# Two-layer transformer trunk with paged attention, convolution, pooling and memory cross-attention

A Trainium2 kernel in raw Bass, and a series of changes to it. Each change is traced through the code, then its result is given.

Every engine runs its own stream of a `Fori` loop over `DEPTH` = 2 layers. Weight units are loaded into two slots of `raw`, the scalar engine copies them to `w_hi`, the vector engine subtracts to get `w_lo`, and the PE multiplies with both. Products and transposes, other than those sent to the fixed banks of `M`, go by turns to `G`, two pairs of two 2 KiB PSUM banks chosen by `t % 2`: the PE counts finished turns on `acc_ready`, the vector engine counts consumed turns on `acc_free`, and `take` waits until the turn two earlier has been freed. For cached keys the PE transposes a batch (of the memory keys, half a batch) into a pair. The scalar engine's `key_half` copies bank 0 into `att_kt` or `mem_kt` and counts `kt_half`, the vector engine copies bank 1 and frees the turn, and from batch 2 of a layer on `score_done` tells both when a key slot may be rewritten.

## The inputs

The reference program's inputs, by name, type and shape:

~~~text
x_prompt: float32 [1, 256, 1024]
x_sample: float32 [8, 4, 1024]
cache_att_k: float32 [2, 20, 128, 4, 128]
cache_att_v: float32 [2, 20, 128, 4, 128]
cache_mem_k: float32 [2, 8, 256, 4, 256]
cache_mem_v: float32 [2, 8, 256, 4, 256]
state_pool: float32 [2, 8, 15, 256]
state_conv: float32 [2, 8, 30, 256]
page_table: int32 [8, 2]
mem_prompt: float32 [1, 256, 1024]
ln_ffn1: float32 [2, 1024]
w_ffn1_in: float32 [2, 1024, 5632]
w_ffn1_out: float32 [2, 2816, 1024]
ln_mix: float32 [2, 1024]
w_in: float32 [2, 1024, 2304]
pool_w: float32 [2, 4, 64, 64]
pool_scale: float32 [2, 256]
conv_dw_w: float32 [2, 31, 256]
conv_dw_b: float32 [2, 256]
conv_ln_g: float32 [2, 256]
conv_ln_b: float32 [2, 256]
conv_pw_w: float32 [2, 256, 256]
conv_pw_b: float32 [2, 256]
att_q_norm: float32 [2, 128]
att_k_norm: float32 [2, 128]
w_out: float32 [2, 1024, 1024]
ln_cross: float32 [2, 1024]
ln_mem: float32 [2, 1024]
w_cq: float32 [2, 1024, 1024]
w_ckv: float32 [2, 1024, 2048]
cq_norm: float32 [2, 256]
ck_norm: float32 [2, 256]
w_co: float32 [2, 1024, 1024]
ln_ffn2: float32 [2, 1024]
w_ffn2_in: float32 [2, 1024, 5632]
w_ffn2_out: float32 [2, 2816, 1024]
~~~

## The kernel

This version passes the check below. Parts that the changes do not touch are left out, as marked.

~~~python
from contextlib import ExitStack
import numpy as np
import concourse.bass as bass
from concourse import mybir
F32 = mybir.dt.float32
F32R = mybir.dt.float32r
I32 = mybir.dt.int32
ACT = mybir.ActivationFunctionType
ALU = mybir.AluOpType
AX = mybir.AxisListType
P = 128
D_MODEL, SEQ, DEPTH, SAMPLES, NEW, PAST, PAGE = 1024, 256, 2, 8, 4, 256, 128
TS = SAMPLES * NEW
T = SEQ + TS
KD = D_MODEL // P
D_FF = ((8 * D_MODEL // 3 + 127) // 128) * 128
KF = D_FF // P
POOL_W, CONV_W, HEADS, DH = 256, 256, 4, 128
ATT_W = HEADS * DH
WINDOWS = (2, 4, 8, 16)
PBUF, CONV_K = max(WINDOWS) - 1, 31
CBUF = CONV_K - 1
N_MEM, MDH = 256, 256
PAGES = PAST // PAGE
ROPE_DIM, THETA = DH // 4, 500000.0
EPS = 1e-6
MASKED = -1e30
PX = PBUF + SEQ + SAMPLES * (PBUF + NEW)
CX = CBUF + SEQ + SAMPLES * (CBUF + NEW)
ROWS = SAMPLES * HEADS * NEW
COLS = {}
# ... lines 32 to 35 left out
N_CONST = _at
PROWS = {}
# ... lines 38 to 43 left out
N_PROWS = _at
CX_ORDER = []
for _n in range(4):
    CX_ORDER += ["ckv"] + ["cq_stat"] * 2 * (_n == 0) + ["mem_k"] * 4
CX_ORDER += ["ckv", "ckv", "mkt", "mkt", "ckv", "cx_s", "cx_s", "ckv", "cx_pt", "cx_pt", "cx_o", "cx_o"]
UNITS, TURNS = {}, {}
_u = _t = 0
for _name, _nu, _nt in (("f1in", KF, KF), ("f1out", 12, 4), ("state_in", 0, 1), ("win", 9, 9), ("qk_stat", 0, 4),
                        ("rope", 0, 4), ("pool", 0, 1), ("state_out", 0, 1), ("tok", 0, 3), ("att_k", 0, SAMPLES),
                        ("att_s", 0, 2), ("att_pt", 0, 2), ("att_o", 0, 2), ("pw", 0, 1), ("wout", 4, 4),
                        ("cq", 4, 4), ("ckv", 8, 0), *((_n, 0, 1) for _n in CX_ORDER), ("co", 4, 4), ("f2in", KF, KF),
                        ("f2out", 12, 4)):
    if _nu:
# ... lines 57 to 60 left out
N_UNITS = _u
RING_UNITS = N_UNITS + N_UNITS % 2
N_TURNS = _t
assert N_TURNS % 2 == 0
UNIT = 2048
OUT_PARTS = (8, 8, KF - 16)
def shape_constants():
    c = np.zeros((P, N_CONST), np.float32)
    def put(name, a):
        c[:a.shape[0], COLS[name][0]:COLS[name][0] + a.shape[1]] = a
# ... lines 71 to 90 left out
def trunk_kernel(nc, a, o):
    with ExitStack() as ctx:
        cursor = [nc.sbuf_base + (-nc.sbuf_base) % 64]
        def at(name, shape, dt, offset):
            return nc.alloc_sbuf_tensor_at(name, [P, *shape], dt, offset=offset)
        def region(n_elems):
            start = cursor[0]
            cursor[0] += 4 * n_elems
            cursor[0] += (-cursor[0]) % 32
            return start
        def sb(name, shape, dt=F32):
            return at(name, shape, dt, region(int(np.prod(shape))))
# ... lines 103 to 160 left out
        def az(name, shape):
            start = zpos[0]
            zpos[0] += (4 * int(np.prod(shape)) + 31) // 32 * 32
            assert zpos[0] <= arena + 8 * KF * T, name
            return at(name, shape, F32, start)
# ... lines 166 to 185 left out
        G = ctx.enter_context(nc.psum_tensor("pairs", [P, 2, 2, 512], F32))
        M = ctx.enter_context(nc.psum_tensor("fixed", [P, 4, 512], F32))
        SCORES, STAT, TP, NEWS = 0, 1, 2, 3
        def sem(name):
            return ctx.enter_context(nc.semaphore(name))
        raw_landed = [sem(f"raw_landed{i}") for i in range(2)]
        hi_ready, lo_ready, unit_used = sem("hi_ready"), sem("lo_ready"), sem("unit_used")
        acc_ready, acc_free = sem("acc_ready"), sem("acc_free")
        const_landed, rows_landed, pages_landed = sem("const_landed"), sem("rows_landed"), sem("pages_landed")
        mem_landed, x_landed = sem("mem_landed"), sem("x_landed")
# ... lines 196 to 204 left out
        kv_landed = [sem(f"kv_landed{i}") for i in range(2)]
        v_used, kt_half, score_done = sem("v_used"), sem("kt_half"), sem("score_done")
        s_copied, s_scored, s_bias, s_exp, s_probs, s_turned, s_probs_t = (
            sem(n) for n in ("s_copied", "s_scored", "s_bias", "s_exp", "s_probs", "s_turned", "s_probs_t"))
# ... lines 209 to 217 left out
        def cc(name, parts=P):
            return const[0:parts, COLS[name][0]:COLS[name][1]]
        ident = cc("ident")
        def par(name, k=0):
            r = PROWS[name][0] + k
            return prm[:, r:r + 1]
        def ap(t, offset, dims, parts=P, part0=0):
            full = t[part0:part0 + parts]
            return bass.AP(tensor=full.tensor, offset=full.offset + offset, ap=[[full.ap[0][0], parts], *dims])
        sm = lambda i, n=1: small[:, i:i + n]
        eps = sm(0)
        def pool_diff(c):
            return pool_d[:, c, :]
        def normalise_probs(dve, L, exp_sem, exp_value, tile, parts, done):
            dve.wait_ge(exp_sem, exp_value)
            dve.reciprocal(sm(48, 8), sm(24, 8))
            dve.drain()
            for h in range(HEADS):
                for c, s in enumerate(parts):
                    dve.tensor_scalar(tile[:, h, s], tile[:, h, s], sm(48 + 2 * h + c), None, ALU.mult).then_inc(done, 1)
        def raw_value(L, i, u):
            per_layer = RING_UNITS // 2 - (u % 2) * (RING_UNITS - N_UNITS)
            return 32 * (L * per_layer + i + u // 2 + 1)
        def half_value(L, i, u, half):
            return L * (2 * RING_UNITS) + i * 4 + (2 * u + half + 1)
        def half_inc(u, half):
            return 1 + (2 * (RING_UNITS - N_UNITS) if (u == N_UNITS - 1 and half) else 0)
        def turn_value(L, i, t):
            return L * N_TURNS + i * 2 + (t + 1)
        def passed(L, i, t):
            return turn_value(L, i, t) + 2
        def release(u):
# ... lines 250 to 252 left out
            for name in UNITS:
                nu = {"f1out": 12, "f2out": 12}.get(name)
                if nu and UNITS[name] <= prev < UNITS[name] + nu:
# ... lines 256 to 258 left out
                    return "turn", TURNS[name][m]
            name = [n for n in UNITS if UNITS[n] <= prev and (n.startswith("f") or n in ("win", "wout", "cq", "ckv", "co"))][-1]
            return "turn", TURNS[name][prev - UNITS[name]]
        def chunks_of(u):
            for f in ("f1out", "f2out"):
                if UNITS[f] <= u < UNITS[f] + 12:
                    return OUT_PARTS[(u - UNITS[f]) % 3]
            return 8
        block = ctx.enter_context(nc.Block())
        @block.sync
        def _(sp):
# ... lines 270 to 274 left out
            def load(L, i, u, src, nk=8, gates=False):
                sp.wait_ge(lo_ready, half_value(L, i, u, 1))
                sp.sem_inc(sp_passed, 1)
                dst = raw[:, u % 2, 0:nk * 256]
                if gates:
                    dst = dst.rearrange("p (k g c) -> p k g c", g=2, c=P)
                    for g in range(2):
                        sp.dma_start(dst[:, :, g, :], src[:, :, g, :]).then_inc(raw_landed[u % 2], 16)
                else:
                    sp.dma_start(dst.rearrange("p (k c) -> p k c", c=256), src).then_inc(raw_landed[u % 2], 32)
            def ffn_in(L, name, w):
                v = w.rearrange("l (k p) (g m c) -> l m p k g c", p=P, g=2, c=P)
                with sp.Fori(0, KF // 2) as i:
                    for j in range(2):
                        load(L, i, UNITS[name] + j, v[L, i * 2 + j], gates=True)
            def ffn_out(L, name, w):
                v = w.rearrange("l (k p) (m c) -> l m p k c", p=P, c=256)
                for m in range(4):
                    for n, nk in enumerate(OUT_PARTS):
                        load(L, 0, UNITS[name] + 3 * m + n, v[L, m, :, 8 * n:8 * n + nk, :], nk)
            def square(L, name, w, order):
                v = w.rearrange("l (k p) (m c) -> l m p k c", p=P, c=256)
                for n, m in enumerate(order):
                    load(L, 0, UNITS[name] + n, v[L, m])
            with sp.Fori(0, DEPTH) as L:
# ... lines 300 to 302 left out
                square(L, "wout", a["w_out"], range(4))
                square(L, "cq", a["w_cq"], range(4))
                square(L, "ckv", a["w_ckv"], range(8))
                square(L, "co", a["w_co"], range(4))
                ffn_in(L, "f2in", a["w_ffn2_in"])
# ... lines 308 to 313 left out
        def _(pool):
# ... lines 315 to 329 left out
            def page(L, n, cache):
                if n >= SAMPLES + 2:
                    pool.wait_ge(v_used, L * (2 * SAMPLES) + n - SAMPLES - 1)
                elif n >= 2:
                    pool.wait_ge(acc_ready, passed(L, 0, TURNS["att_k"][n - 2]))
                pool.sem_inc(pool_passed, 1)
                for c in range(PAGES):
                    i = (n % SAMPLES) * PAGES + c
                    which = pool.value_load(pages[0:1, i:i + 1], min_val=0, max_val=cache.shape[1] - 1)
                    pool.dma_start(att_kv[:, n % 2, c, :], cache[L, bass.ds(which, 1), :, :, :].rearrange("o p h d -> p (o h d)")
                                   ).then_inc(kv_landed[n % 2], 16)
            with pool.Fori(0, DEPTH) as L:
# ... lines 342 to 351 left out
                for n in range(SAMPLES, 2 * SAMPLES):
                    page(L, n, a["cache_att_v"])
                pool.wait_ge(acc_free, passed(L, 0, TURNS["tok"][2]))
                for name, tile in (("att_k", k_tok), ("att_v", v_tok)):
                    pool.dma_start(o["p_" + name][L].rearrange("o (c p) h d -> p (o c) (h d)", p=P), tile[:, 0:2, :]).then_inc(out_landed, 16)
# ... lines 357 to 364 left out
                for n in range(2 * SAMPLES):
                    cache = a["cache_mem_k"] if n < SAMPLES else a["cache_mem_v"]
                    if 2 <= n < SAMPLES + 2:
                        pool.wait_ge(acc_ready, passed(L, 0, TURNS["mem_k"][2 * (n - 2) + 1]))
                    else:
                        before = SAMPLES - 1 if n < 2 else n - 2
# ... lines 371 to 374 left out
                pool.wait_ge(mk_ready, L * 8 + 8)
                pool.wait_ge(acc_free, passed(L, 0, TURNS["ckv"][7]))
                pool.dma_start(o["p_mem_k"][L, 0].rearrange("(c p) h d -> p c (h d)", p=P), mk[:, :, :]).then_inc(out_landed, 16)
                pool.dma_start(o["p_mem_v"][L, 0].rearrange("(c p) h d -> p c (h d)", p=P), mv[:, :, :]).then_inc(out_landed, 16)
# ... lines 379 to 381 left out
        def kv_value(L, n):
            per_layer = 16 * (SAMPLES * PAGES + SAMPLES)
            done = n // 2 + 1
            att = min(done, SAMPLES)
            return L * per_layer + 16 * (att * PAGES + (done - att))
        @block.scalar
        def _(act):
            def copy(out, in_):
                return act.activation(out, in_, ACT.Copy)
            def split(L, i, u, base=0):
                n = chunks_of(u) * 128
                act.wait_ge(raw_landed[u % 2], raw_value(L, i, u))
                kind, n_before = release(u)
                if kind == "turn":
                    act.wait_ge(acc_ready, passed(L, i, n_before))
                else:
                    act.wait_ge(unit_used, L * 16 + n_before + 1)
                for half in range(2):
                    s = slice(half * n, half * n + n)
                    copy(w_hi[:, u % 2, s], raw[:, u % 2, s]).then_inc(hi_ready, half_inc(u, half))
            def norm(L, n):
                for k in range(KD):
                    if n == 0:
                        act.wait_ge(acc_free, passed(L, 0, -1))
                    else:
                        act.wait_ge(acc_free, passed(L, 0, TURNS[("", "f1out", "wout", "co")[n]][k // 2]))
                    act.activation(squares[:, k, :], x[:, k, :], ACT.Square).then_inc(sq_ready, 1)
                act.wait_ge(stat_ready, L * 4 + n + 1)
                act.activation(norm_r[:, :], M[:, STAT, 0:T], ACT.Sqrt, bias=eps, scale=1.0 / D_MODEL).then_inc(root_ready, 1)
            def ffn(L, first, fin, fout):
                n0 = 0 if fin == "f1in" else KF
                u0, t0 = UNITS[fin], TURNS[fin][0]
                with act.Fori(0, KF // 2) as i:
                    for j in range(2):
                        split(L, i, u0 + j + 1)
                        act.wait_ge(acc_ready, passed(L, i, t0 + j))
                        act.activation(silu[:, (t0 + j) % 2, :], G[:, (t0 + j) % 2, 0, 0:T], ACT.Silu).then_inc(silu_ready, 1)
                u0 = UNITS[fout]
# ... lines 420 to 430 left out
            with act.Fori(0, DEPTH) as L:
# ... lines 432 to 435 left out
                for n in range(9):
                    split(L, 0, UNITS["win"] + n + 1)
                    if n == 1:
                        act.wait_ge(acc_ready, passed(L, 0, TURNS["win"][1]))
                        act.activation(conv_gate[:, :, :], G[:, (TURNS["win"][1]) % 2, :, 0:T], ACT.Sigmoid).then_inc(gate_ready, 1)
                act.wait_ge(acc_ready, passed(L, 0, TURNS["win"][8]))
                for j in range(4):
                    act.wait_ge(acc_free, passed(L, 0, TURNS["win"][3 + j]))
                    act.activation(squares[:, 2 * j:2 * j + 2, :], z[:, 2 * j:2 * j + 2, :], ACT.Square).then_inc(zsq_ready, 1)
                for j in range(4):
                    t = TURNS["qk_stat"][j]
                    act.wait_ge(acc_ready, passed(L, 0, t))
                    if j >= 2:
                        act.wait_ge(z_normed, L * 4 + j - 1)
                    act.activation(rq[:, j % 2, :, :], G[:, t % 2, :, 0:T], ACT.Sqrt, bias=eps, scale=1.0 / DH).then_inc(rq_ready, 1)
                def key_half(L, t, n, out):
                    act.wait_ge(acc_ready, passed(L, 0, t))
                    copy(out, G[:, t % 2, 0, :]).then_inc(kt_half, 1)
                for b in range(SAMPLES):
                    if b >= 2:
                        act.wait_ge(score_done, L * 17 + b - 1)
                    key_half(L, TURNS["att_k"][b], b, att_kt[:, b % 2, 0:2, :].rearrange("p h c -> p (h c)"))
                for h in range(HEADS):
                    act.wait_ge(p_bias, L * 2 + 1)
                    for c, s in ((0, slice(0, 128)), (1, slice(128, 384))):
                        act.activation(probs[:, h, s], probs[:, h, s], ACT.Exp, bias=sm(16 + 2 * h + c), scale=DH ** -0.5,
                                       accum_out=sm(24 + 2 * h + c)).then_inc(p_exp, 1)
                act.wait_ge(s_bias, L * 2 + 1)
                act.activation(sprobs[:, :], sprobs[:, :], ACT.Exp, bias=sm(5), scale=DH ** -0.5, accum_out=sm(6)).then_inc(s_exp, 1)
                act.wait_ge(ln_centred, L + 1)
                act.activation(conv_sq[:, :, :], conv_acc[:, :, :], ACT.Square).then_inc(ln_sq, 1)
                act.wait_ge(ln_var, L + 1)
                act.activation(norm_r[:, :], M[:, STAT, 0:T], ACT.Sqrt, bias=eps, scale=1.0 / CONV_W).then_inc(ln_root, 1)
                act.wait_ge(ln_out, L + 1)
                act.activation(conv_act[:, :, :], conv_acc[:, :, :], ACT.Silu).then_inc(conv_silu, 1)
                for n in range(4):
                    split(L, 0, UNITS["wout"] + n + 1)
                norm(L, 2)
                for n in range(4):
                    split(L, 0, UNITS["cq"] + n + 1)
                act.wait_ge(acc_ready, passed(L, 0, TURNS["cq"][3]))
                for j in range(4):
                    act.wait_ge(acc_free, passed(L, 0, TURNS["cq"][j]))
                    act.activation(squares[:, 2 * j:2 * j + 2, :], z[:, 2 * j:2 * j + 2, :], ACT.Square).then_inc(zsq_ready, 1)
                for n in range(4):
                    t = TURNS["ckv"][n]
                    split(L, 0, UNITS["ckv"] + n + 1)
                    for c in range(2):
                        act.wait_ge(acc_ready, passed(L, 0, t))
                        act.activation(G[:, t % 2, c, 256:512], G[:, t % 2, c, 0:MDH], ACT.Square,
                                       accum_out=sm(32 + 4 * c + n)).then_inc(mk_sq, 1)
                    if n == 0:
                        for j in range(2):
                            t = TURNS["cq_stat"][j]
                            act.wait_ge(acc_ready, passed(L, 0, t))
                            act.activation(rq[:, j % 2, :, :], G[:, t % 2, :, 0:T], ACT.Sqrt, bias=eps, scale=1.0 / MDH).then_inc(rq_ready, 1)
                    for b in (2 * n, 2 * n + 1):
                        for half in range(2):
                            if b >= 2 and half == 0:
                                act.wait_ge(score_done, L * 17 + SAMPLES + 1 + b - 1)
                            key_half(L, TURNS["mem_k"][2 * b + half], b,
                                     mem_kt[:, b % 2, 4 * half:4 * half + 2, :].rearrange("p h c -> p (h c)"))
                act.activation(sm(40, 8), sm(32, 8), ACT.Sqrt, bias=eps, scale=1.0 / MDH).then_inc(mk_root, 1)
                split(L, 0, UNITS["ckv"] + 5)
                act.wait_ge(s_bias, L * 2 + 2)
                act.activation(cx_sprobs[:, :], M[:, TP, 0:N_MEM], ACT.Exp, bias=sm(5), scale=MDH ** -0.5, accum_out=sm(6)).then_inc(s_exp, 1)
                split(L, 0, UNITS["ckv"] + 6)
                split(L, 0, UNITS["ckv"] + 7)
                for j in range(2):
                    t = TURNS["cx_s"][j]
                    act.wait_ge(cx_bias, L * 2 + j + 1)
                    for e in range(2):
# ... lines 508 to 517 left out
        def _(dve):
            def tt(out, in0, in1, op):
                return dve.tensor_tensor(out, in0, in1, op)
            def stt(out, in0, scalar, in1, op0, op1):
                return dve.scalar_tensor_tensor(out, in0, scalar, in1, op0, op1)
            def split(L, i, u):
                n = chunks_of(u) * 128
                for half in range(2):
                    s = slice(half * n, half * n + n)
                    dve.wait_ge(hi_ready, half_value(L, i, u, half))
                    tt(w_lo[:, u % 2, s], raw[:, u % 2, s], w_hi[:, u % 2, s].bitcast(F32), ALU.subtract
                       ).then_inc(lo_ready, half_inc(u, half))
# ... lines 530 to 542 left out
            def norm(L, n, gain):
                dve.wait_ge(root_ready, L * 4 + n + 1)
                dve.reciprocal(norm_r[:, :], norm_r[:, :])
                dve.drain()
                def step(k):
                    return lambda: stt(norm_tmp[:, k, :], x[:, k, :], par(gain, k), norm_r[:, :], ALU.mult, ALU.mult)
                hi_lo([(step(k), norm_tmp[:, k, :], h_hi[:, k, :], h_lo[:, k, :]) for k in range(KD)],
                      lambda ins, k: ins.then_inc(h_ready, 1))
            def free(ins):
                return ins.then_inc(acc_free, 1)
            def acc(L, t, i=0):
                dve.wait_ge(acc_ready, passed(L, i, t))
                return G[:, t % 2, :, :]
            def residual(L, t, m, scale):
                pair = acc(L, t)
                free(stt(x[:, 2 * m:2 * m + 2, :], pair[:, :, 0:T], scale, x[:, 2 * m:2 * m + 2, :], ALU.mult, ALU.add))
            def ffn(L, which, fin, fout):
# ... lines 560 to 574 left out
                for m in range(4):
# ... lines 576 to 578 left out
                    residual(L, TURNS[fout][m], m, 0.5)
            dve.sem_inc(acc_free, 2)
            dve.sem_inc(lo_ready, 4)
            dve.sem_inc(mixer_idle, 1)
# ... lines 583 to 600 left out
            with dve.Fori(0, DEPTH) as L:
# ... lines 602 to 609 left out
                def pool_new(c):
                    return pxt[:, c, PBUF + SEQ:].rearrange("p (b r) -> p b r", b=SAMPLES)
                def conv_new(c):
                    return cxt[:, c, CBUF + SEQ:].rearrange("p (b r) -> p b r", b=SAMPLES)
# ... lines 614 to 696 left out
                def scaled(c):
                    return lambda: dve.tensor_scalar(mix_tmp[:, c, :], mix_tmp[:, c, :], par("pool_scale", c), None, ALU.mult)
# ... lines 699 to 723 left out
                for b in range(SAMPLES):
                    pair = acc(L, TURNS["att_k"][b])
                    if b >= 2:
                        dve.wait_ge(score_done, L * 17 + b - 1)
                    dve.wait_ge(kt_half, L * 24 + b + 1)
                    free(dve.tensor_copy(att_kt[:, b % 2, 2:4, :].rearrange("p h c -> p (h c)"), pair[:, 1, :]))
                    taps(4 * b, min(4 * b + 4, CONV_K))
# ... lines 731 to 802 left out
                def gained(k):
                    return lambda: dve.tensor_scalar(mix_mem(k), mem_t[:, k, :], par("ln_mem", k), None, ALU.mult)
                def mix_mem(k):
                    return mix_tmp[:, k % 2, 0:N_MEM]
                for n in range(4):
                    split(L, 0, UNITS["cq"] + n + 1)
                    pair = acc(L, TURNS["cq"][n])
                    if n == 0:
                        dve.wait_ge(tiles_free, 2 * L + 1)
                    free(dve.tensor_copy(z[:, 2 * n:2 * n + 2, :], pair[:, :, 0:T]))
                    hi_lo([(gained(k), mix_mem(k), y_hi[:, k, 0:N_MEM], y_lo[:, k, 0:N_MEM]) for k in (2 * n, 2 * n + 1)],
                          lambda ins, k: ins.then_inc(m_ready, 1))
                def ckv_out(n):
                    pair = acc(L, TURNS["ckv"][n])
                    if n < HEADS:
                        dve.wait_ge(mk_sq, L * 8 + 2 * n + 2)
                        free(dve.tensor_copy(mk[:, :, n * MDH:(n + 1) * MDH], pair[:, :, 0:MDH]))
                    else:
                        free(dve.tensor_copy(mv[:, :, (n - HEADS) * MDH:(n - HEADS + 1) * MDH], pair[:, :, 0:MDH]))
                for n in range(4):
                    split(L, 0, UNITS["ckv"] + n + 1)
                    ckv_out(n)
                    if n == 0:
                        for j in range(2):
                            dve.wait_ge(rq_ready, L * 6 + 4 + j + 1)
                            acc(L, TURNS["cq_stat"][j])
                            free(dve.reciprocal(rq[:, j, :, :], rq[:, j, :, :]))
                            dve.drain()
                            for h in (2 * j, 2 * j + 1):
                                for d in range(2):
                                    last = stt(z[:, 2 * h + d, :], z[:, 2 * h + d, :], par("cq_norm", d), rq[:, j, h % 2, :], ALU.mult, ALU.mult)
                        last.then_inc(z_done, 1)
                    for b in (2 * n, 2 * n + 1):
                        for half in range(2):
                            pair = acc(L, TURNS["mem_k"][2 * b + half])
                            if b >= 2 and half == 0:
                                dve.wait_ge(score_done, L * 17 + SAMPLES + 1 + b - 1)
                            dve.wait_ge(kt_half, L * 24 + SAMPLES + 2 * b + half + 1)
                            free(dve.tensor_copy(mem_kt[:, b % 2, 4 * half + 2:4 * half + 4, :].rearrange("p h c -> p (h c)"), pair[:, 1, :]))
                dve.wait_ge(score_done, L * 17 + 2 * SAMPLES + 1)
                dve.tensor_copy(score_t[:, 0:N_MEM], M[:, SCORES, 0:N_MEM]).then_inc(s_copied, 1)
                split(L, 0, UNITS["ckv"] + 5)
                dve.wait_ge(mk_root, L + 1)
                dve.reciprocal(sm(56, 8), sm(40, 8))
                dve.drain()
                for c in range(2):
                    for h in range(HEADS):
                        s = slice(h * MDH, (h + 1) * MDH)
                        stt(mk[:, c, s], mk[:, c, s], sm(56 + 4 * c + h), ck_gain[:, :], ALU.mult, ALU.mult).then_inc(mk_ready, 1)
                ckv_out(4)
                dve.wait_ge(s_scored, L * 2 + 2)
                dve.tensor_reduce(sm(64), M[:, TP, 0:N_MEM], AX.X, ALU.max, negate=True)
                dve.drain()
                dve.tensor_scalar(sm(5), sm(64), MDH ** -0.5, None, ALU.mult).then_inc(s_bias, 1)
                dve.wait_ge(s_exp, L * 2 + 2)
                dve.reciprocal(sm(7), sm(6))
                dve.drain()
                dve.tensor_scalar(cx_sprobs[:, :], cx_sprobs[:, :], sm(7), None, ALU.mult).then_inc(s_probs, 1)
                split(L, 0, UNITS["ckv"] + 6)
                ckv_out(5)
                for j in range(2):
                    pair = acc(L, TURNS["mkt"][j])
                    free(dve.tensor_copy(mkt[:, 4 * j:4 * j + 4, :].rearrange("p (e k) t -> p e k t", e=2),
                                         pair.rearrange("p e (k t) -> p e k t", k=2)))
                dve.wait_ge(s_turned, L * 2 + 2)
                dve.tensor_copy(cx_sprobs_t[:, :], M[:, SCORES, 0:N_MEM]).then_inc(s_probs_t, 1)
                split(L, 0, UNITS["ckv"] + 7)
                ckv_out(6)
                for j in range(2):
# ... lines 872 to 914 left out
        def _(pe):
            def mm(out, lhsT, rhs, start=True, stop=True, **kw):
                return pe.matmul(out, lhsT, rhs, start=start, stop=stop, **kw)
            def take(L, t, i=0):
                pe.wait_ge(acc_free, turn_value(L, i, t))
                return G[:, t % 2, :, :]
            def unit(L, i, u, pair, rhs, first=True, last=True, nk=8, k0=0, tokens=T, wait=None):
# ... lines 922 to 934 left out
            def norm(L, n):
                for k in range(KD):
                    pe.wait_ge(sq_ready, L * 32 + 8 * n + k + 1)
                    ins = mm(M[:, STAT, 0:T], ones[:, :], squares[:, k, :], k == 0, k == KD - 1)
                ins.then_inc(stat_ready, 1)
            def h(k):
                return h_hi[:, k, :], h_lo[:, k, :]
            def h_wait(L, n):
                return lambda k: pe.wait_ge(h_ready, L * 32 + 8 * n + k + 1)
# ... lines 944 to 955 left out
            def turn(out, in_, n=P):
                return pe.transpose(out, in_, ident[0:n, 0:n])
# ... lines 958 to 979 left out
            with pe.Fori(0, DEPTH) as L:
# ... lines 981 to 1004 left out
                pair = take(L, TURNS["pool"][0])
                pe.wait_ge(pooled, L + 1)
                pe.wait_ge(mixer_params, L * 96 + 96)
                for c in range(2):
                    d = pool_diff(c)
                    mm(pair[:, c, 0:SEQ], pool_w[:, c, :], d[:, PBUF:PBUF + SEQ])
                    new = d[:, PBUF + SEQ:].rearrange("p (b r) -> p b r", b=SAMPLES)[:, :, PBUF:]
                    ins = mm(pair[:, c, SEQ:T].rearrange("p (b t) -> p b t", b=SAMPLES), pool_w[:, c, :], new)
                ins.then_inc(acc_ready, 1)
                pair = take(L, TURNS["state_out"][0])
                pe.wait_ge(fresh_ready, L + 1)
                for k in range(4):
                    turn(pair[0:TS, 0, k * P:(k + 1) * P], fresh[:, k, :])
                for c in range(2):
                    turn(pair[0:PBUF, 1, c * P:(c + 1) * P], pxt[:, c, SEQ:SEQ + PBUF])
                    ins = turn(pair[0:CBUF, 1, 256 + c * P:256 + (c + 1) * P], cxt[:, c, SEQ:SEQ + CBUF])
                ins.then_inc(acc_ready, 1)
                pe.wait_ge(z_done, L * 5 + 4)
                for c in range(3):
                    pair = take(L, TURNS["tok"][c])
                    n = P if c < 2 else TS
                    for hd in range(HEADS):
                        turn(pair[0:n, 0, hd * P:(hd + 1) * P], z[:, HEADS + hd, c * P:c * P + n])
                        ins = turn(pair[0:n, 1, hd * P:(hd + 1) * P], v_t[:, hd, c * P:c * P + n])
                    ins.then_inc(acc_ready, 1)
                def row(b, hd):
                    return slice((b * HEADS + hd) * NEW, (b * HEADS + hd + 1) * NEW)
                def queries(b, k):
                    return z[:, k, SEQ + b * NEW:SEQ + (b + 1) * NEW]
                def att_scores(b):
                    pe.wait_ge(acc_free, passed(L, 0, TURNS["att_k"][b]))
                    for hd in range(HEADS):
                        for c in range(PAGES):
                            ins = mm(M[:, SCORES, c * P + row(b, hd).start:c * P + row(b, hd).stop],
                                     att_kt[:, b % 2, hd, c * P:(c + 1) * P], queries(b, hd))
                    ins.then_inc(score_done, 1)
                for b in range(SAMPLES):
                    pair = take(L, TURNS["att_k"][b])
                    pe.wait_ge(kv_landed[b % 2], kv_value(L, b))
                    for hd in range(HEADS):
                        for c in range(PAGES):
                            col = 256 * (hd % 2) + P * c
                            ins = turn(pair[:, hd // 2, col:col + P], att_kv[:, b % 2, c, hd * P:(hd + 1) * P])
                    ins.then_inc(acc_ready, 1)
                    if b > 0:
                        att_scores(b - 1)
                att_scores(SAMPLES - 1)
                for hd in range(HEADS):
                    out = M[0:TS, SCORES, PAST:PAST + ROWS].rearrange("p (b h t) -> p b h t", b=SAMPLES, h=HEADS)[:, :, hd, :]
                    ins = mm(out, z[:, HEADS + hd, SEQ:T], z[:, hd, SEQ:T].rearrange("p (b t) -> p b t", b=SAMPLES))
                ins.then_inc(score_done, 1)
                for j in range(2):
                    pair = take(L, TURNS["att_s"][j])
                    for e in range(2):
                        hd = 2 * j + e
                        mm(pair[:, e, 0:P], z[:, hd, 0:P], z[:, HEADS + hd, 0:P])
                        ins = mm(pair[:, e, P:384], z[:, hd, P:SEQ], z[:, HEADS + hd, 0:SEQ])
                    ins.then_inc(acc_ready, 1)
                pe.wait_ge(s_copied, L * 2 + 1)
                for c in range(2):
                    turn(M[:, TP, c * P:(c + 1) * P], score_t[:, c * P:(c + 1) * P])
                turn(M[:, TP, PAST:PAST + TS], score_t[0:TS, PAST:], TS).then_inc(s_scored, 1)
                pe.wait_ge(conv_done, L + 1)
# ... lines 1068 to 1087 left out
                for j in range(2):
                    pair = take(L, TURNS["att_o"][j])
                    pe.wait_ge(acc_free, passed(L, 0, TURNS["att_pt"][j]))
                    for e in range(2):
                        hd = 2 * j + e
# ... lines 1093 to 1117 left out
                def y(k):
                    return y_hi[:, k, :], y_lo[:, k, :]
                pe.wait_ge(y_ready, L * 6 + 5)
                pe.wait_ge(acc_free, passed(L, 0, TURNS["att_o"][1]))
                for n in range(4):
                    pair = take(L, TURNS["wout"][n])
                    unit(L, 0, UNITS["wout"] + n, pair, y)
                norm(L, 2)
                for n in range(4):
                    pair = take(L, TURNS["cq"][n])
                    unit(L, 0, UNITS["cq"] + n, pair, h, wait=h_wait(L, 2))
                def ckv(n):
                    u = UNITS["ckv"] + n
                    pair = take(L, TURNS["ckv"][n])
                    for k in range(KD):
                        if k % 4 == 0:
                            pe.wait_ge(lo_ready, half_value(L, 0, u, k // 4) + 4)
                        s = slice(k * 256, (k + 1) * 256)
                        for c in range(2):
                            tok = slice(c * P, (c + 1) * P)
                            out = pair[:, c, 0:256]
                            mm(out, y_hi[:, k, tok], w_hi[:, u % 2, s], k == 0, False)
                            mm(out, y_hi[:, k, tok], w_lo[:, u % 2, s], False, False)
                            ins = mm(out, y_lo[:, k, tok], w_hi[:, u % 2, s], False, k == KD - 1)
                    ins.then_inc(acc_ready, 1)
                def mem_keys(b):
                    pe.wait_ge(kv_landed[b % 2], kv_value(L, 2 * SAMPLES + b))
                    for half in range(2):
                        pair = take(L, TURNS["mem_k"][2 * b + half])
                        for q in range(4):
                            for c in range(2):
                                hd = 4 * half + q
                                col = 256 * (q % 2) + P * c
                                ins = turn(pair[:, q // 2, col:col + P], mem_kv[:, b % 2, c, hd * P:(hd + 1) * P])
                        ins.then_inc(acc_ready, 1)
                def mem_scores(b):
                    pe.wait_ge(acc_free, passed(L, 0, TURNS["mem_k"][2 * b + 1]))
                    for hd in range(HEADS):
                        for c in range(2):
                            for d in range(2):
                                ins = mm(M[:, SCORES, c * P + row(b, hd).start:c * P + row(b, hd).stop],
                                         mem_kt[:, b % 2, 2 * hd + d, c * P:(c + 1) * P], queries(b, 2 * hd + d), d == 0, d == 1)
                    ins.then_inc(score_done, 1)
                def mem_values(b):
                    n = 3 * SAMPLES + b
                    pe.wait_ge(kv_landed[n % 2], kv_value(L, n))
                    for hd in range(KD):
                        for c in range(2):
                            col = c * P + (b * HEADS + hd // 2) * NEW
                            ins = mm(M[:, NEWS, hd * TS + b * NEW:hd * TS + (b + 1) * NEW], mem_kv[:, n % 2, c, hd * P:(hd + 1) * P],
                                     cx_sprobs_t[:, col:col + NEW], c == 0, c == 1)
                    ins.then_inc(v_used, 1)
                pe.wait_ge(m_ready, L * 8 + 8)
                for n in range(4):
                    ckv(n)
                    if n == 0:
                        for j in range(2):
                            pair = take(L, TURNS["cq_stat"][j])
                            pe.wait_ge(zsq_ready, L * 8 + 4 + 2 * j + 2)
                            for e in range(2):
                                for d in range(2):
                                    ins = mm(pair[:, e, 0:T], ones[:, :], squares[:, 4 * j + 2 * e + d, :], d == 0, d == 1)
                            ins.then_inc(acc_ready, 1)
                    for b in (2 * n, 2 * n + 1):
                        if b > 0:
                            if b == 1:
                                pe.wait_ge(z_done, L * 5 + 5)
                            mem_scores(b - 1)
                        mem_keys(b)
                mem_scores(SAMPLES - 1)
                ckv(4)
                pe.wait_ge(s_copied, L * 2 + 2)
                for c in range(2):
                    ins = turn(M[:, TP, c * P:(c + 1) * P], score_t[:, c * P:(c + 1) * P])
                ins.then_inc(s_scored, 1)
                ckv(5)
                pe.wait_ge(mk_ready, L * 8 + 8)
                for j in range(2):
# ... lines 1196 to 1203 left out
                for c in range(2):
                    ins = turn(M[:, SCORES, c * P:(c + 1) * P], cx_sprobs[:, c * P:(c + 1) * P])
                ins.then_inc(s_turned, 1)
                ckv(6)
                pe.wait_ge(acc_free, passed(L, 0, TURNS["mkt"][1]))
                for j in range(2):
                    pair = take(L, TURNS["cx_s"][j])
                    for e in range(2):
                        for c in range(2):
                            for d in range(2):
                                hd = 2 * (2 * j + e) + d
                                ins = mm(pair[:, e, 256 * c:256 * c + 256], z[:, hd, c * P:(c + 1) * P], mkt[:, hd, :], d == 0, d == 1)
                    ins.then_inc(acc_ready, 1)
                pe.wait_ge(s_probs_t, L * 2 + 2)
                for b in range(0, 3):
                    mem_values(b)
                ckv(7)
                for b in range(3, 5):
                    mem_values(b)
                for j in range(2):
                    pair = take(L, TURNS["cx_pt"][j])
                    pe.wait_ge(p_probs, L * 16 + 8 + 4 * j + 4)
                    for e in range(2):
                        for c in range(2):
                            for m in range(2):
                                ins = turn(pair[:, e, 256 * m + P * c:256 * m + P * c + P],
                                           cx_probs[:, 2 * j + e, 256 * c + P * m:256 * c + P * m + P])
                    ins.then_inc(acc_ready, 1)
                mem_values(5)
                for j in range(2):
                    pair = take(L, TURNS["cx_o"][j])
                    pe.wait_ge(acc_free, passed(L, 0, TURNS["cx_pt"][j]))
                    for e in range(2):
                        hh = 2 * j + e
                        for d in range(2):
                            s = slice((2 * hh + d) * P, (2 * hh + d + 1) * P)
                            for m in range(2):
                                ins = mm(pair[:, e, 256 * d:256 * d + 256], mv[:, m, s], cx_probs_t[:, hh, 256 * m:256 * m + 256], m == 0, m == 1)
                    ins.then_inc(acc_ready, 1)
                for b in range(6, SAMPLES):
                    mem_values(b)
                pe.wait_ge(y_ready, L * 6 + 6)
                pe.wait_ge(acc_free, passed(L, 0, TURNS["cx_o"][1]))
                for n in range(4):
                    pair = take(L, TURNS["co"][n])
                    unit(L, 0, UNITS["co"] + n, pair, y)
                ffn(L, 1, 3, "f2in", "f2out")
            pe.wait_ge(acc_free, N_TURNS * DEPTH + 2)
            for c in range(3):
                if c == 2:
                    pe.wait_ge(rows_ready, 1)
                n = P if c < 2 else TS
                for k in range(KD):
                    ins = turn(M[0:n, 2 * (c % 2) + k // 4, (k % 4) * P:(k % 4 + 1) * P], x[:, k, c * P:c * P + n])
                ins.then_inc(start_turned, 1)
_OUTS = {
    "y_prompt": (1, SEQ, D_MODEL), "y_sample": (SAMPLES, NEW, D_MODEL),
    "p_att_k": (DEPTH, 1, SEQ, HEADS, DH), "p_att_v": (DEPTH, 1, SEQ, HEADS, DH),
    "p_mem_k": (DEPTH, 1, N_MEM, HEADS, MDH), "p_mem_v": (DEPTH, 1, N_MEM, HEADS, MDH),
    "p_pool": (DEPTH, 1, PBUF, POOL_W), "p_conv": (DEPTH, 1, CBUF, CONV_W),
    "s_att_k": (DEPTH, SAMPLES, NEW, HEADS, DH), "s_att_v": (DEPTH, SAMPLES, NEW, HEADS, DH),
    "s_pool": (DEPTH, SAMPLES, PBUF, POOL_W), "s_conv": (DEPTH, SAMPLES, CBUF, CONV_W),
}
def kernel(**inputs):
# ... lines 1268 to 1274 left out
    ins = {key[3:]: nc.dram_tensor(key, a.shape, _mybir.dt.from_np(a.dtype), kind="ExternalInput").ap() for key, a in arrays.items()}
    outs = {name: nc.dram_tensor(f"out_{name}", shape, _mybir.dt.float32, kind="ExternalOutput").ap() for name, shape in _OUTS.items()}
# ... lines 1277 to 1280 left out
~~~

## The check

Each version is built for the chip and then run in the instruction-level simulator with its race detector on. The run must end, and the outputs must be finite and agree with the reference within bounds. A version can fail by a data race (a PSUM bank conflict among them), a semaphore race, a deadlock, NaN or inf, wrong values, a read of memory that it has not written, or a refusal by the build. The simulator fills memory that was never written with NaN and refuses most reads of bytes that still belong to an earlier tile.

## Change 1, to the kernel above

~~~diff
--- before.py
+++ after.py
@@ -837,7 +837,6 @@
                             pair = acc(L, TURNS["mem_k"][2 * b + half])
                             if b >= 2 and half == 0:
                                 dve.wait_ge(score_done, L * 17 + SAMPLES + 1 + b - 1)
-                            dve.wait_ge(kt_half, L * 24 + SAMPLES + 2 * b + half + 1)
                             free(dve.tensor_copy(mem_kt[:, b % 2, 4 * half + 2:4 * half + 4, :].rearrange("p h c -> p (h c)"), pair[:, 1, :]))
                 dve.wait_ge(score_done, L * 17 + 2 * SAMPLES + 1)
                 dve.tensor_copy(score_t[:, 0:N_MEM], M[:, SCORES, 0:N_MEM]).then_inc(s_copied, 1)
@@ -1033,6 +1032,7 @@
                     return z[:, k, SEQ + b * NEW:SEQ + (b + 1) * NEW]
                 def att_scores(b):
                     pe.wait_ge(acc_free, passed(L, 0, TURNS["att_k"][b]))
+                    pe.wait_ge(kt_half, L * 24 + b + 1)
                     for hd in range(HEADS):
                         for c in range(PAGES):
                             ins = mm(M[:, SCORES, c * P + row(b, hd).start:c * P + row(b, hd).stop],
@@ -1152,6 +1152,7 @@
                         ins.then_inc(acc_ready, 1)
                 def mem_scores(b):
                     pe.wait_ge(acc_free, passed(L, 0, TURNS["mem_k"][2 * b + 1]))
+                    pe.wait_ge(kt_half, L * 24 + SAMPLES + 2 * b + 2)
                     for hd in range(HEADS):
                         for c in range(2):
                             for d in range(2):
@@ -1232,6 +1233,7 @@
                 mem_values(5)
                 for j in range(2):
                     pair = take(L, TURNS["cx_o"][j])
+                    pe.wait_ge(acc_free, passed(L, 0, TURNS["ckv"][7]))
                     pe.wait_ge(acc_free, passed(L, 0, TURNS["cx_pt"][j]))
                     for e in range(2):
                         hh = 2 * j + e
~~~

The change drops the DVE's `kt_half` wait before its `mem_kt` copy, and adds PE waits on `kt_half` in `att_scores` and `mem_scores` and on `acc_free` before `cx_o`. Two things are to be checked: whether both halves of `mem_kt` are written before `mem_scores` reads them, and whether the scalar engine's `key_half` has read its bank of `G` before a later turn overwrites it.

`key_half` writes parts `4 * half:4 * half + 2` of `mem_kt`, and the vector engine writes the other two of each half. The scalar engine counts 8 on `kt_half` for `att_kt`, then two per batch, so the new wait for `L * 24 + SAMPLES + 2 * b + 2` covers both its copies. The `acc_free` wait covers the vector engine's. The read is ordered.

Let `ckv(0)` be turn c. By `CX_ORDER`, batch 1's half 0 is turn c+5 and `ckv(1)` is c+7, on the same pair. Its `take` waits only until the vector engine has freed c+5, which now follows the copy of bank 1 alone. In layer 0 the PE's latest `kt_half` wait, in `mem_scores(0)`, asks for 10. Batch 1's first copy is increment 11, and `mem_scores(1)` comes after `ckv(1)`. The `lo_ready` wait rests on `split` calls that both engines issue before these copies.

So `ckv(1)` can write bank 0 while `key_half` still has to read it. The Trainium skill's page "PSUM — Partial Sum Buffer" says that the hardware does not arbitrate this.

Verdict: it fails with a data race.

Result: the version failed with a data race.

~~~text
PsumBankConflict: PSUM bank conflict (core 0): PE WRITE(pairs) and the earlier Activation READ(pairs) both use PSUM bank 2, partitions 0-31, and nothing orders them: the earlier instruction is Activation instruction #198 and engine PE is only synchronized with Activation instructions through #197. Two engines may not access one 2048-byte PSUM bank within the same 32-partition quadrant at the same time, reads included and whether or not their bytes overlap (here partitions 0-127 on Activation and 0-127 on PE): the bank is one single-ported RAM per partition and the hardware does not arbitrate. On trn2 the NEFF runs to completion and NRT reports TRAINIUM_NC_ERROR_TYPE_PSUM_COLLISION (NRT_EXEC_COMPLETED_WITH_ERR, code 1004), a colliding read can return corrupted data and a colliding Activation or DVE write is mostly dropped; measured for every pairing of a PE write, an Activation read or write and a DVE read or write in one block, clean across quadrants and across banks. Order the two with a semaphore wait, or put them on different banks. (neuron-cc's scheduler fences such pairs, in a pass concourse does not run; Tile serializes the accesses to each PSUM bank.)
[cut]
~~~

## Change 2, to the kernel above

~~~diff
--- before.py
+++ after.py
@@ -1033,6 +1033,7 @@
                     return z[:, k, SEQ + b * NEW:SEQ + (b + 1) * NEW]
                 def att_scores(b):
                     pe.wait_ge(acc_free, passed(L, 0, TURNS["att_k"][b]))
+                    pe.wait_ge(kt_half, L * 24 + b + 1)
                     for hd in range(HEADS):
                         for c in range(PAGES):
                             ins = mm(M[:, SCORES, c * P + row(b, hd).start:c * P + row(b, hd).stop],
@@ -1152,6 +1153,7 @@
                         ins.then_inc(acc_ready, 1)
                 def mem_scores(b):
                     pe.wait_ge(acc_free, passed(L, 0, TURNS["mem_k"][2 * b + 1]))
+                    pe.wait_ge(kt_half, L * 24 + SAMPLES + 2 * b + 2)
                     for hd in range(HEADS):
                         for c in range(2):
                             for d in range(2):
@@ -1232,6 +1234,7 @@
                 mem_values(5)
                 for j in range(2):
                     pair = take(L, TURNS["cx_o"][j])
+                    pe.wait_ge(acc_free, passed(L, 0, TURNS["ckv"][7]))
                     pe.wait_ge(acc_free, passed(L, 0, TURNS["cx_pt"][j]))
                     for e in range(2):
                         hh = 2 * j + e
~~~

The change adds PE waits on `kt_half` in `att_scores` and `mem_scores`, and on `acc_free` for the last `ckv` turn before `cx_o`. Two things are to be checked: whether `kt_half` reaches each awaited value without needing a PE instruction that follows the wait, and whether the vector engine frees `TURNS["ckv"][7]` without needing a `cx_o` result.

`key_half` adds one to `kt_half` per copy: 8 for `att_kt` and 16 for `mem_kt`, 24 a layer. In `att_scores(b)` the new wait for `L * 24 + b + 1` follows the `acc_free` wait on `att_k[b]`. The vector engine frees that turn by a copy that stands behind its own `dve.wait_ge(kt_half, L * 24 + b + 1)`. In `mem_scores(b)` the preceding `acc_free` wait is on `mem_k[2 * b + 1]`, whose copy has `half` equal to 1 and waits for `L * 24 + SAMPLES + 2 * b + 2`, the same number. Both counts are reached when the PE meets the new lines, so neither blocks.

`CX_ORDER` ends with `ckv`, two `cx_pt` and two `cx_o`. With c as the turn of `ckv(7)`, the `cx_o` turns are c+3 and c+4. Within a layer `take` asks `acc_free` for c+4 and c+5, while `passed` of c is only c+3. The new wait asks for less than the line above it, so it needs no `cx_o` result.

The added lines move no data and close no circle.

Verdict: it passes the check.

Result: the version passed the check.

## Change 3, on top of change 2

~~~diff
--- before.py
+++ after.py
@@ -1153,7 +1153,6 @@
                         ins.then_inc(acc_ready, 1)
                 def mem_scores(b):
                     pe.wait_ge(acc_free, passed(L, 0, TURNS["mem_k"][2 * b + 1]))
-                    pe.wait_ge(kt_half, L * 24 + SAMPLES + 2 * b + 2)
                     for hd in range(HEADS):
                         for c in range(2):
                             for d in range(2):
~~~

The change removes the PE's `kt_half` wait from `mem_scores`, which leaves the `acc_free` wait on the batch's second `mem_k` turn. Two things are to be checked: whether that `acc_free` value implies that the scalar engine's `key_half` has written both its parts of `mem_kt`, and whether each `mem_kt` slot is rewritten only after `score_done` covers its last read.

The matmuls of `mem_scores(b)` stand behind the `acc_free` wait on `mem_k[2 * b + 1]`. The vector engine frees that turn by its copy for `half` = 1, which follows `dve.wait_ge(kt_half, L * 24 + SAMPLES + 2 * b + half + 1)`, or `L * 24 + 2 * b + 10`. The scalar engine counts 8 for `att_kt` and then two per batch, so that value includes both copies of batch b. The chain is scalar copy, `kt_half`, vector copy, `acc_free`, PE read, and it holds without the removed line.

For `b >= 2` both writers wait at half 0 for `score_done` of `L * 17 + SAMPLES + 1 + b - 1`. The attention part gives 9 a layer, so this means b-1 memory batches scored, ending with b-2, the last user of slot `b % 2`. The increment sits on the last matmul, and the Trainium skill's page "TensorE: Matmul & The Clock Gate" says that matmuls complete in program order. In the next layer, batches 0 and 1 wait on `acc_ready` of transposes issued after all these reads.

Verdict: it passes the check.

Result: the version passed the check.

## Change 4, on top of change 2

~~~diff
--- before.py
+++ after.py
@@ -1033,7 +1033,6 @@
                     return z[:, k, SEQ + b * NEW:SEQ + (b + 1) * NEW]
                 def att_scores(b):
                     pe.wait_ge(acc_free, passed(L, 0, TURNS["att_k"][b]))
-                    pe.wait_ge(kt_half, L * 24 + b + 1)
                     for hd in range(HEADS):
                         for c in range(PAGES):
                             ins = mm(M[:, SCORES, c * P + row(b, hd).start:c * P + row(b, hd).stop],
~~~

The change removes the PE's `kt_half` wait from `att_scores`, which leaves the `acc_free` wait on the batch's `att_k` turn. Two things are to be checked: whether each `att_kt` slot is rewritten only after `score_done` covers the matmuls that read it, and whether that `acc_free` value implies that the scalar engine's `key_half` has written its half of `att_kt`.

`att_kt` has two slots, chosen by `b % 2`. The scalar engine writes heads 0:2 and the vector engine heads 2:4, and for `b >= 2` each first waits for `score_done` of `L * 17 + b - 1`. A layer counts 8 attention batches, 1 for the new tokens and 8 memory batches, 17 in all. The value therefore means batches 0 to b-2 scored, and b-2 was the slot's last user. `att_scores` increments on its last matmul, and the Trainium skill's page "TensorE: Matmul & The Clock Gate" has matmuls complete in program order. Batches 0 and 1 of the next layer wait on `acc_ready` of transposes issued after these reads. Every rewrite follows the last read.

The PE's remaining wait asks `acc_free` for `passed` of `att_k[b]`. The vector engine frees that turn by its copy of bank 1, behind `dve.wait_ge(kt_half, L * 24 + b + 1)`. Batch b's `key_half` is increment b+1 of the layer's 24. Scalar copy, `kt_half`, vector copy, `acc_free` and PE read thus form one chain, and the bank's next `take` hangs on the same count.

Verdict: it passes the check.

Result: the version passed the check.
